# A change to a kernel

A Trainium2 kernel in Tile. Each change is traced through the code before it is run; then its result is given, and at the end why.

## The inputs

From the reference program:

~~~python
D_MODEL = 4096
BATCH = 1
SEQ = 256
DEPTH = 1
MEM_LEN = 256
SWA_HEADS = 16
SWA_KV_HEADS = 4
SWA_HEAD_DIM = 128
WINDOW = 128
BLOCK = 128
M_HEADS = 4
M_QK_DIM = 128
M_V_DIM = 256
M_CHUNK = 128
CONV_WIDTH = 4
X_HEADS = 4
X_HEAD_DIM = 256
NUM_BUCKETS = 32
MAX_DISTANCE = 128
SWA_W = SWA_HEADS * SWA_HEAD_DIM
SWA_KV_W = SWA_KV_HEADS * SWA_HEAD_DIM
M_QK_W = M_HEADS * M_QK_DIM
M_V_W = M_HEADS * M_V_DIM
X_W = X_HEADS * X_HEAD_DIM
MIX_W = SWA_W + M_V_W + X_W
IN_SPLITS = (
    SWA_W, SWA_KV_W, SWA_KV_W, SWA_W,
    M_QK_W, M_QK_W, M_V_W, M_HEADS, M_HEADS, M_V_W, M_V_W,
    X_W, X_W,
)
IN_W = sum(IN_SPLITS)
DEEPNORM_ALPHA = (2.0 * DEPTH) ** 0.25
DEEPNORM_BETA = (8.0 * DEPTH) ** -0.25
LN_EPS = 1e-5
HEAD_NORM_EPS = 1e-6
kernel_name = "hymba_swa_mlstm_memxattn_deepnorm"
_first_inputs = setup_inputs
_narrow_inputs = setup_inputs
~~~

The reference program's inputs, by name, type and shape:

~~~text
x: float32 [1, 256, 4096]
mem: float32 [1, 256, 4096]
w_in: float32 [4096, 11272]
conv_w: float32 [4, 1024]
conv_b: float32 [1024]
b_i: float32 [4]
b_f: float32 [4]
m_norm_g: float32 [1024]
rel_bias: float32 [32, 16]
sinks: float32 [16]
w_mem_kv: float32 [4096, 2048]
w_out: float32 [4096, 4096]
ln_g: float32 [4096]
ln_b: float32 [4096]
~~~

## The kernel

This version passes the check below.

~~~python
import math
from collections import deque
from contextlib import ExitStack
from functools import partial
import concourse.bass as bass
import concourse.tile as tile
from concourse import mybir
from concourse._compat import with_exitstack
F32 = mybir.dt.float32
F32R = mybir.dt.float32r
AF = mybir.ActivationFunctionType
ALU = mybir.AluOpType
AX = mybir.AxisListType
P = 128
D = 4096
T = 256
KT = D // P
NEG = -1.0e30
ALPHA = 2.0 ** 0.25
LN_EPS = 1e-5
HEAD_NORM_EPS = 1e-6
LOOK = 2
HELD = 8
WARM = 2
QS = 128 ** -0.5
XS = 256 ** -0.5
A_Q, A_K, A_V, A_Z = 0, 2048, 2560, 3072
M_Q, M_K, M_V, M_I, M_F, M_O, M_Z = 5120, 5632, 6144, 7168, 7172, 7176, 8200
C_Q, C_Z = 9224, 10248
K_ORDER = list(range(16, 24)) + list(range(24, 32)) + list(range(0, 16))
@with_exitstack
def hybrid_layer(ctx, tc, t, out):
    nc = tc.nc
    PSUM = bass.MemoryType.PSUM
    const = ctx.enter_context(tc.tile_pool(name="const", bufs=1))
    unit = ctx.enter_context(tc.tile_pool(name="unit", bufs=34))
    raws = ctx.enter_context(tc.tile_pool(name="raws", bufs=4))
    his = ctx.enter_context(tc.tile_pool(name="his", bufs=3))
    los = ctx.enter_context(tc.tile_pool(name="los", bufs=3))
    half = ctx.enter_context(tc.tile_pool(name="half", bufs=6))
    quarter = ctx.enter_context(tc.tile_pool(name="quarter", bufs=6))
    small = ctx.enter_context(tc.tile_pool(name="small", bufs=2))
    dram = ctx.enter_context(tc.tile_pool(name="dram", bufs=1, space=bass.MemoryType.DRAM))
    acc = ctx.enter_context(tc.tile_pool(name="acc", bufs=4, space=PSUM))
    att = ctx.enter_context(tc.tile_pool(name="att", bufs=4, space=PSUM))
    def U(name, shape=(P, 4, 256), dt=F32):
        return unit.tile(list(shape), dt, name=name, tag="u")
    def H(name, shape=(P, 2, 256), dt=F32):
        return half.tile(list(shape), dt, name=name, tag="h")
    def Q(name, shape=(P, T), dt=F32):
        return quarter.tile(list(shape), dt, name=name, tag="q")
    def psum(name, shape):
        tl = att.tile([P, 512], F32, name=name, tag="att")
        n = 1
        for s in shape[1:]:
            n *= s
        v = tl[: shape[0], :n]
        if len(shape) == 3:
            v = v.rearrange("p (a b) -> p a b", a=shape[1])
        elif len(shape) == 4:
            v = v.rearrange("p (a b c) -> p a b c", a=shape[1], b=shape[2])
        return v
    wr, wc, wv = t["w_rows"], t["w_cols"], t["w_mv"]
    stream, ready, stages = deque(), deque(), deque()
    clock = [0, 0]
    behind = [None]
    def split(hi, lo, raw):
        nc.scalar.copy(hi, raw)
        nc.vector.tensor_tensor(lo, raw, hi.bitcast(F32), op=ALU.subtract)
    def raw_tile():
        return raws.tile([P, 1024], F32, name="raw", tag="raw")
    def act_tile(c):
        return U(f"act{c}", (P, 2, 2, 256), F32R)
    def load_act(src, dst, c):
        raw = raw_tile()
        nc.sync.dma_start(raw, src[:, c * 1024:(c + 1) * 1024])
        for u in range(2):
            a = act_tile(u)
            split(a[:, :, 0], a[:, :, 1],
                  raw[:, u * 512:(u + 1) * 512].rearrange("p (a b) -> p a b", a=2))
            dst.append(a)
    def w_tiles(pool):
        if pool == "unit":
            return [U(nm, (P, 1024), F32R) for nm in ("hiu", "lou")]
        return [his.tile([P, 1024], F32R, name="hi", tag="hi"),
                los.tile([P, 1024], F32R, name="lo", tag="lo")]
    def load_w(src, shape, pool=""):
        n = shape[0] * shape[1]
        hi, lo = w_tiles(pool)
        raw = raw_tile()
        nc.sync.dma_start(raw[:, :n], src)
        split(hi[:, :n], lo[:, :n], raw[:, :n])
        return [v[:, :n].rearrange("p (a b) -> p a b", a=shape[0]) for v in (hi, lo)]
    def load_first(act, dst, w):
        ra, rw = raw_tile(), raw_tile()
        hi, lo = w_tiles("")
        a = [act_tile(0), act_tile(1)]
        for k in range(4):
            r = ra[:, k * 256:(k + 1) * 256]
            nc.sync.dma_start(r, act[:, k * 256:(k + 1) * 256])
            split(a[k // 2][:, k % 2, 0], a[k // 2][:, k % 2, 1], r)
            if k < 2:
                s = slice(k * 512, (k + 1) * 512)
                nc.sync.dma_start(rw[:, s], w[:, s])
                split(hi[:, s], lo[:, s], rw[:, s])
        dst.extend(a)
        ready.append([v.rearrange("p (a b) -> p a b", a=2) for v in (hi, lo)])
    def fetch(look=LOOK):
        while stream and len(ready) <= look:
            item = stream.popleft()
            if item[0] == "act":
                load_act(*item[1:])
            elif item[0] == "first":
                load_first(*item[1:])
            else:
                ready.append(load_w(*item[1:]))
        return ready.popleft()
    def later(fn, gap=2):
        stages.append((fn, gap, clock[0]))
    def pump():
        clock[0] += 1
        while stages and clock[0] >= stages[0][1] + max(stages[0][2], clock[1]):
            clock[1] = clock[0]
            with tc.issue_after(behind[0].ins):
                stages.popleft()[0]()
    def flush():
        while stages:
            stages.popleft()[0]()
    def act_of(act, k):
        a = act[k // 2]
        return a[:, k % 2, 0], a[:, k % 2, 1]
    def mm3(o, xhl, w, kk, tok, cols, first, last):
        xh, xl = xhl
        wh, wl = w[0][:, kk, cols], w[1][:, kk, cols]
        nc.tensor.matmul(o, xh[:, tok], wh, start=first, stop=False)
        nc.tensor.matmul(o, xh[:, tok], wl, start=False, stop=False)
        behind[0] = nc.tensor.matmul(o, xl[:, tok], wh, start=False, stop=last)
    tiles = [slice(0, P), slice(P, T)]
    def rows_tiles():
        return [acc.tile([P, 512], F32, name=f"rows{i}", tag="acc") for i in range(2)]
    def rows_block(get, ncol):
        ps = rows_tiles()
        for g in range(16):
            w = fetch()
            for kk in range(2):
                n = 2 * g + kk
                for i in range(2):
                    mm3(ps[i][:, :ncol], get(n), w, kk, tiles[i], slice(0, ncol), n == 0, n == KT - 1)
            pump()
        return ps
    def cols_block(act, out):
        ps = acc.tile([P, 2, T], F32, name="cols", tag="acc")
        for g in range(4):
            wh, wl = fetch()
            for kk in range(8):
                k = 8 * g + kk
                a = act[k // 2][:, k % 2]
                nc.tensor.matmul(ps, wh[:, kk], a, start=(k == 0), stop=False)
                behind[0] = nc.tensor.matmul(ps[:, 0], wl[:, kk], a[:, 0], start=False, stop=(k == KT - 1))
            pump()
        low = Q("low")
        nc.scalar.copy(low, ps[:, 1])
        nc.vector.tensor_tensor(out, ps[:, 0], low, op=ALU.add)
        return out
    mem, x = [], []
    mem_k, x_k = partial(act_of, mem), partial(act_of, x)
    def plan_rows(b, n=1):
        stream.extend(("w", wr[bb, g], (2, 512)) for bb in range(b, b + n) for g in range(16))
    def plan_cols(b, n):
        stream.extend(("w", wc[bb, g], (8, P)) for bb in range(b, b + n) for g in range(4))
    stream.append(("first", t["memT"], mem, wr[0, 0]))
    for g in range(1, 16):
        if g % 2 == 0:
            stream.append(("act", t["memT"], mem, g // 2))
        stream.append(("w", wr[0, g], (2, 512)))
    plan_rows(1)
    for j in range(8):
        for g in range(4):
            stream.append(("w", wc[j, g], (8, P)))
            if g == (1 if j == 7 else 0):
                stream.append(("act", t["xT"], x, j))
    plan_cols(8, 8)
    stream.extend(("w", wv[b, g], (2, 344)) for b in range(3) for g in range(16))
    plan_cols(16, 8)
    plan_rows(2, 4)
    plan_cols(24, 4)
    plan_rows(6)
    plan_cols(28, 40)
    plan_rows(7, 7)
    stream.extend(("w", wr[14, g], (2, 512), "unit" if g >= 11 else "") for g in range(16))
    idle = H("idle", (P, 512))
    nc.vector.memset(idle, 0.0)
    ips = psum("idle_ps", (P, 512))
    for _ in range(WARM):
        nc.tensor.matmul(ips, idle[:, :P], idle, start=True, stop=True)
    memv = [[U(f"memv{i}{v}", (P, 1024), F32R) for v in "hl"] for i in range(2)]
    for b in range(2):
        ps = rows_block(mem_k, 512)
        for i in range(2):
            split(*[v[:, b * 512:(b + 1) * 512] for v in memv[i]], ps[i])
    def cload(name, shape, src):
        c = const.tile(list(shape), F32, name=name)
        nc.gpsimd.dma_start(c, src)
        return c
    ident = cload("ident", (P, P), t["ident"])
    causal = cload("causal", (P, P), t["causal"])
    sel = cload("sel", (4, 4, P), t["sel"])
    sink = cload("sink", (P, 16), t["sinks"].partition_broadcast(P))
    convw = cload("convw", (P, 8, 4), t["conv_w"])
    convb = cload("convb", (P, 8), t["conv_b"])
    bi, bf = cload("bi", (4, 1), t["b_i"]), cload("bf", (4, 1), t["b_f"])
    buck = cload("buck", (33, 384), t["buckets"])
    rb = const.tile([33, 16], F32, name="rb")
    nc.gpsimd.dma_start(rb[:32], t["rel_bias"])
    nc.gpsimd.dma_start(rb[32:33], t["neg"])
    ones4 = const.tile([4, P], F32, name="ones4")
    nc.vector.memset(ones4, 1.0)
    bias_d = const.tile([16, 384], F32, name="bias_d")
    bias_dram = [dram.tile([4, P, 384], F32, name=f"bias_dram{g}") for g in range(4)]
    def bias_stage():
        ps = psum("bias_ps", (16, 384))
        nc.tensor.matmul(ps, rb, buck, start=True, stop=True)
        nc.scalar.copy(bias_d, ps)
    def bias_spread(g):
        nc.gpsimd.dma_start(bias_dram[g], bias_d[4 * g:4 * g + 4].unsqueeze(1).to_broadcast([4, P, 384]))
    later(bias_stage)
    for g in range(4):
        later(partial(bias_spread, g), 8)
    def load_bias(g):
        b = U(f"bias{g}")
        src = bass.AP(bias_dram[g].tensor, bias_dram[g].offset + 127,
                      [[383, P], [P * 384, 4], [1, 256]])
        nc.gpsimd.dma_start(b, src)
        return b
    def pair(name, n=4, w=T):
        return [U(f"{name}{v}", (P, n, w), F32R) for v in "hl"]
    def product3(o, lhs, rhs, first=True, last=True):
        nc.tensor.matmul(o, lhs[0], rhs[0], start=first, stop=False)
        nc.tensor.matmul(o, lhs[0], rhs[1], start=False, stop=False)
        nc.tensor.matmul(o, lhs[1], rhs[0], start=False, stop=last)
    memk = [pair(f"memk{i}") for i in range(2)]
    def cols_split(act, dst, j):
        z = cols_block(act, Q("z"))
        split(dst[0][:, j], dst[1][:, j], z)
    for j in range(8):
        cols_split(mem, memk[j // 4], j % 4)
    cq = [pair(f"cq{i}") for i in range(2)]
    co = [U(f"co{i}") for i in range(2)]
    def cross_head(h):
        p, pT = H("c_p"), [H(f"c_pT{v}", dt=F32R) for v in "hl"]
        def scores():
            sc = psum("c_sc", (P, 2, 256))
            for i in range(2):
                for d in range(2):
                    j = 2 * h + d
                    product3(sc[:, i], [v[:, j % 4, i * P:(i + 1) * P] for v in cq[j // 4]],
                             [v[:, j % 4] for v in memk[j // 4]], d == 0, d == 1)
            nm = small.tile([P, 2], F32, name="c_nm")
            nc.vector.tensor_reduce(nm, sc, axis=AX.X, op=ALU.max, negate=True)
            nc.vector.tensor_scalar_mul(nm, nm, XS)
            ssum = small.tile([P, 2], F32, name="c_sum")
            for i in range(2):
                nc.scalar.activation(p[:, i], sc[:, i], AF.Exp, bias=nm[:, i:i + 1], scale=XS,
                                     accum_out=ssum[:, i:i + 1])
            rs = small.tile([P, 2], F32, name="c_rs")
            nc.vector.reciprocal(rs, ssum)
            for i in range(2):
                nc.vector.tensor_scalar_mul(p[:, i], p[:, i], rs[:, i:i + 1])
        def turn():
            tp = psum("c_tp", (P, 2, 2, P))
            for m in range(2):
                for i in range(2):
                    nc.tensor.transpose(tp[:, m, i], p[:, i, m * P:(m + 1) * P], ident)
            split(*[v.rearrange("p a b -> p (a b)") for v in pT], tp.rearrange("p a b c -> p (a b c)"))
        def values():
            o = psum("c_o", (P, 2, 256))
            for d in range(2):
                s = slice(h * 256 + d * P, h * 256 + (d + 1) * P)
                for m in range(2):
                    product3(o[:, d], [v[:, s] for v in memv[m]], [v[:, m] for v in pT], m == 0, m == 1)
            nc.vector.tensor_copy(co[h // 2][:, (h % 2) * 2:(h % 2) * 2 + 2], o)
        later(scores)
        later(turn)
        later(values)
    for j in range(8):
        cols_split(x, cq[j // 4], j % 4)
        if j % 2:
            cross_head(j // 2)
    vext = [U(f"vext{i}", (P, 4, 257)) for i in range(2)]
    gate = [small.tile([P, 8], F32, name=f"gate{i}", bufs=1) for i in range(2)]
    for i in range(2):
        nc.gpsimd.memset(vext[i][:, :, 256:257], 1.0)
    for b in range(3):
        ps = rows_block(x_k, 344)
        lo, hi = b * 344, (b + 1) * 344
        for i in range(2):
            for h in range(4):
                s, e = max(lo, h * 256), min(hi, (h + 1) * 256)
                if s < e:
                    nc.scalar.copy(vext[i][:, h, s - h * 256:e - h * 256], ps[i][:, s - lo:e - lo])
            if b == 2:
                nc.vector.tensor_copy(gate[i], ps[i][:, 336:344])
    g4_units = []
    def g4(name, n=T):
        if n == 1:
            return small.tile([4, 1], F32, name=name, bufs=1)
        k = len(g4_units)
        g4_units.append(U(f"g4_{k // 4}", (4, 4, T)) if k % 4 == 0 else g4_units[k - k % 4])
        return g4_units[k][:, k % 4, :n]
    ig, fg, cc, rr = g4("ig"), g4("fg"), g4("cc"), g4("rr")
    bc, cm, en, mt = g4("bc"), g4("cm"), g4("en"), g4("mt")
    af, ef, uf, lnu = g4("af"), g4("ef"), g4("uf"), g4("lnu")
    ru, logf, inter = g4("ru"), g4("logf"), g4("inter")
    ga, wst, win = small.tile([4, P], F32, name="ga", bufs=1), g4("wst", P), \
        small.tile([4, P], F32, name="win", bufs=1)
    mloc, mnew, nmnew = g4("mloc", 1), g4("mnew", 1), g4("nmnew", 1)
    gcol = small.tile([P, 5, 4], F32, name="gcol", bufs=1)
    dec = U("dec", (P, 4, 2, P))
    def gates_turn():
        gps = psum("g_ps", (4, 2, T))
        for i in range(2):
            for k in range(2):
                nc.tensor.matmul(gps[:, k, i * P:(i + 1) * P], gate[i][:, 4 * k:4 * k + 4], ident,
                                 start=True, stop=True)
        nc.vector.tensor_scalar_add(ig, gps[:, 0], bi)
        nc.vector.tensor_scalar_add(fg, gps[:, 1], bf)
        nc.vector.scalar_tensor_tensor(af, fg, -1.0, fg, op0=ALU.mult, op1=ALU.max)
        nc.scalar.activation(ef, af, AF.Exp, scale=-1.0)
    def gates_u():
        nc.vector.tensor_scalar_add(uf, ef, 1.0)
        nc.scalar.activation(lnu, uf, AF.Ln)
        nc.vector.reciprocal(ru, uf)
        nc.vector.scalar_tensor_tensor(af, uf, 1.0, ef, op0=ALU.subtract, op1=ALU.subtract)
        nc.vector.tensor_tensor(af, af, ru, op=ALU.mult)
    def gates_log():
        nc.vector.tensor_tensor(lnu, lnu, af, op=ALU.subtract)
        nc.vector.scalar_tensor_tensor(logf, fg, 0.0, lnu, op0=ALU.min, op1=ALU.subtract)
        for c in range(2):
            s = slice(c * P, (c + 1) * P)
            nc.vector.tensor_tensor_scan(bc[:, s], ones4, logf[:, s], 0.0, op0=ALU.mult, op1=ALU.add)
        nc.vector.tensor_tensor(cc, ig, bc, op=ALU.subtract)
    def gates_max():
        for c in range(2):
            s = slice(c * P, (c + 1) * P)
            nc.vector.tensor_tensor_scan(cm[:, s], ones4, cc[:, s], -3.0e38, op0=ALU.mult, op1=ALU.max)
        nc.vector.tensor_scalar_add(ga, cc[:, :P], bc[:, P - 1:P])
        nc.vector.tensor_reduce(mloc, ga, axis=AX.X, op=ALU.max)
        nc.vector.tensor_tensor(mnew, mloc, bc[:, P - 1:P], op=ALU.max)
        nc.vector.tensor_scalar_mul(nmnew, mnew, -1.0)
        nc.scalar.activation(wst, ga, AF.Exp, bias=nmnew)
    def gates_exp():
        nc.vector.tensor_copy(inter[:, :P], bc[:, :P])
        nc.vector.tensor_scalar_add(inter[:, P:], bc[:, P:], mnew)
        nc.vector.tensor_tensor(mt, bc, cm, op=ALU.add)
        nc.vector.tensor_tensor(mt, mt, inter, op=ALU.max)
        nc.vector.tensor_tensor(rr, bc, mt, op=ALU.subtract)
        nc.vector.tensor_tensor(win, inter[:, P:], mt[:, P:], op=ALU.subtract)
        nc.scalar.activation(win, win, AF.Exp)
        nc.scalar.activation(en, mt, AF.Exp, scale=-1.0)
    def gates_cols():
        ps = psum("gcol", (P, 5, 4))
        for n, src in enumerate((cc[:, :P], cc[:, P:], en[:, :P], en[:, P:], wst)):
            nc.tensor.matmul(ps[:, n], src, ident[:4, :4], start=True, stop=True)
        nc.vector.tensor_copy(gcol, ps)
    def decay(hp):
        ps = psum("dec_ps", (P, 2, 256))
        for j in range(2):
            nc.tensor.matmul(ps[:, j], sel[:, 2 * hp + j], rr, start=True, stop=True)
        nc.vector.tensor_tensor(
            dec[:, 2 * hp:2 * hp + 2].rearrange("p a b c -> p (a b) c"),
            ps.rearrange("p a (b c) -> p (a b) c", b=2),
            causal.unsqueeze(1).to_broadcast([P, 4, P]), op=ALU.add)
        for h in (2 * hp, 2 * hp + 1):
            for c in range(2):
                nc.scalar.activation(dec[:, h, c], dec[:, h, c], AF.Exp, bias=gcol[:, c, h:h + 1])
    for fn in (gates_turn, gates_u, gates_log, gates_max, gates_exp, gates_cols):
        later(fn, 1)
    for hp in range(2):
        later(partial(decay, hp), 1)
    mq, mk = U("mq"), U("mk")
    for j in range(8):
        xp = Q("xp", (P, 259))
        nc.gpsimd.memset(xp[:, :3], 0.0)
        cols_block(x, xp[:, 3:])
        y = Q("conv")
        nc.vector.tensor_scalar_mul(y, xp[:, 3:259], convw[:, j, 3:4])
        for i in range(3):
            nc.vector.scalar_tensor_tensor(y, xp[:, i:i + T], convw[:, j, i:i + 1], y,
                                           op0=ALU.mult, op1=ALU.add)
        if j < 4:
            nc.scalar.activation(mq[:, j], y, AF.Silu, bias=convb[:, j:j + 1])
        else:
            nc.scalar.activation(y, y, AF.Silu, bias=convb[:, j:j + 1])
            nc.vector.tensor_scalar_mul(mk[:, j - 4], y, QS)
    kt = H("kt", (P, 4, P))
    state = U("state", (P, 4, 257))
    qw = H("qw", (P, 4, P))
    def keys_turn():
        ps = psum("kt_ps", (P, 4, P))
        for h in range(4):
            nc.tensor.transpose(ps[:, h], mk[:, h, :P], ident)
        nc.scalar.copy(kt, ps)
    def state_of(h):
        wvx = Q("wvx", (P, 257))
        nc.vector.tensor_scalar_mul(wvx, vext[0][:, h], gcol[:, 4, h:h + 1])
        def product():
            ps = psum("st_ps", (P, 257))
            nc.tensor.matmul(ps, kt[:, h], wvx, start=True, stop=True)
            nc.scalar.copy(state[:, h], ps)
        return product
    def states(hp):
        fns = [state_of(2 * hp), state_of(2 * hp + 1)]
        stages.appendleft((lambda: [f() for f in fns], 1, clock[0]))
    def weigh_queries():
        ps = psum("wi_ps", (P, 4, P))
        for h in range(4):
            nc.tensor.matmul(ps[:, h], sel[:, h], win, start=True, stop=True)
        nc.vector.tensor_tensor(qw, ps, mq[:, :, P:], op=ALU.mult)
    def m_scores(hp):
        ps = psum("ms_ps", (P, 2, 2, P))
        for j in range(2):
            for c in range(2):
                s = slice(c * P, (c + 1) * P)
                nc.tensor.matmul(ps[:, j, c], mk[:, 2 * hp + j, s], mq[:, 2 * hp + j, s],
                                 start=True, stop=True)
        dv = dec[:, 2 * hp:2 * hp + 2].rearrange("p a b c -> p (a b c)")
        nc.vector.tensor_tensor(dv, ps.rearrange("p a b c -> p (a b c)"), dv, op=ALU.mult)
    later(keys_turn)
    for hp in range(2):
        later(partial(states, hp), 1)
    later(weigh_queries)
    for hp in range(2):
        later(partial(m_scores, hp), 1)
    mo = [U(f"mo{i}") for i in range(2)]
    for b in range(2):
        ps = rows_block(x_k, 512)
        for i in range(2):
            nc.scalar.activation(mo[i][:, 2 * b:2 * b + 2], ps[i].rearrange("p (a b) -> p a b", a=2),
                                 AF.Sigmoid)
    flush()
    mng = U("mng")
    nc.gpsimd.dma_start(mng.rearrange("p a b -> p (a b)"), t["m_norm_g"].partition_broadcast(P))
    mvs = small.tile([P, 2, 2, 2, 2], F32, name="mvs", bufs=1)
    def m_head(i, h):
        ps = psum("mh_ps", (P, 257))
        nc.tensor.matmul(ps, dec[:, h, i], vext[i][:, h], start=True, stop=(i == 0))
        if i == 1:
            nc.tensor.matmul(ps, qw[:, h], state[:, h], start=False, stop=True)
        den = small.tile([P, 1], F32, name="den")
        nc.vector.tensor_scalar(den, ps[:, 256:257], -1.0, gcol[:, 2 + i, h:h + 1],
                                op0=ALU.mult, op1=ALU.max)
        nc.vector.tensor_tensor(den, ps[:, 256:257], den, op=ALU.max)
        nc.vector.reciprocal(den, den)
        nc.vector.scalar_tensor_tensor(mo[i][:, h], ps[:, :256], den, mo[i][:, h],
                                       op0=ALU.mult, op1=ALU.mult)
        st = small.tile([P, 6], F32, name="st")
        nc.vector.bn_stats(st, mo[i][:, h])
        nc.vector.bn_aggr(mvs[:, h // 2, h % 2, i], st)
    def m_norm(hp):
        rstd = rsqrt(nc, small, mvs[:, hp, :, :, 1], HEAD_NORM_EPS, (P, 2, 2))
        for h in (2 * hp, 2 * hp + 1):
            for i in range(2):
                nc.vector.tensor_scalar(mo[i][:, h], mo[i][:, h], mvs[:, hp, h % 2, i, 0:1],
                                        rstd[:, h % 2, i:i + 1], op0=ALU.subtract, op1=ALU.mult)
    mixh, mixl = [None] * 8, [None] * 8
    def mix_unit(c):
        mixh[c], mixl[c] = U(f"mixh{c}", dt=F32R), U(f"mixl{c}", dt=F32R)
    for hp in range(2):
        for h in (2 * hp, 2 * hp + 1):
            for i in range(2):
                later(partial(m_head, i, h), 2 if hp == 0 else 1)
        later(partial(m_norm, hp), 1)
    def m_mix(b, i, z):
        tp = psum("mt_ps", (P, 4, P))
        zf = z.rearrange("p a b -> p (a b)")
        for q in range(4):
            nc.tensor.transpose(tp[:, q], zf[:, q * P:(q + 1) * P], ident)
        hv = mixh[4 + b][:, :, i * P:(i + 1) * P]
        nc.scalar.copy(hv, tp)
        nc.vector.tensor_tensor(mixl[4 + b][:, :, i * P:(i + 1) * P], tp, hv.bitcast(F32),
                                op=ALU.subtract)
    def m_gate(b, ps, i):
        if i == 0:
            mix_unit(4 + b)
        z = H("mz")
        nc.scalar.activation(z, ps[i].rearrange("p (a b) -> p a b", a=2), AF.Silu)
        nc.vector.tensor_tensor(z, z, mng[:, 2 * b:2 * b + 2], op=ALU.mult)
        nc.vector.tensor_tensor(z, z, mo[i][:, 2 * b:2 * b + 2], op=ALU.mult)
        later(partial(m_mix, b, i, z))
    for b in range(2):
        ps = rows_block(x_k, 512)
        for i in range(2):
            later(partial(m_gate, b, ps, i), 1)
    ak = U("ak")
    for j in range(4):
        cols_block(x, ak[:, j])
    flush()
    av = pair("av", 2, 512)
    ps = rows_block(x_k, 512)
    for i in range(2):
        split(av[0][:, i], av[1][:, i], ps[i])
    ao = [None] * 4
    def swa_group(g, aq, bias):
        t0, t1 = H("t0", (P, 4, P)), U("t1")
        pT = [U(f"a_pT{v}", (P, 2, 512), F32R) for v in "hl"]
        pT0 = [H(f"a_pT0{v}", (P, 512), F32R) for v in "hl"]
        nm, se, ssum = (small.tile([P, 2, 4], F32, name=n) for n in ("a_nm", "a_se", "a_sum"))
        def scores():
            ps = psum("a_s0", (P, 4, P))
            for h in range(4):
                nc.tensor.matmul(ps[:, h], aq[:, h, :P], ak[:, g, :P], start=True, stop=True)
            nc.vector.scalar_tensor_tensor(t0, ps, QS, bias[:, :, P:], op0=ALU.mult, op1=ALU.add)
            for hp in range(2):
                ps = psum("a_s1", (P, 2, 256))
                for j in range(2):
                    nc.tensor.matmul(ps[:, j], aq[:, 2 * hp + j, P:], ak[:, g], start=True, stop=True)
                nc.vector.scalar_tensor_tensor(t1[:, 2 * hp:2 * hp + 2], ps, QS,
                                               bias[:, 2 * hp:2 * hp + 2], op0=ALU.mult, op1=ALU.add)
        def exps():
            nc.vector.tensor_reduce(nm[:, 0], t0, axis=AX.X, op=ALU.max, negate=True)
            nc.vector.tensor_reduce(nm[:, 1], t1, axis=AX.X, op=ALU.max, negate=True)
            sk = sink[:, 4 * g:4 * g + 4].unsqueeze(1).to_broadcast([P, 2, 4])
            nc.vector.scalar_tensor_tensor(nm, sk, -1.0, nm, op0=ALU.mult, op1=ALU.min)
            nc.vector.tensor_tensor(se, nm, sk, op=ALU.add)
            nc.scalar.activation(se, se, AF.Exp)
            for h in range(4):
                nc.scalar.activation(t0[:, h], t0[:, h], AF.Exp, bias=nm[:, 0, h:h + 1],
                                     accum_out=ssum[:, 0, h:h + 1])
        def exps1():
            for h in range(4):
                nc.scalar.activation(t1[:, h], t1[:, h], AF.Exp, bias=nm[:, 1, h:h + 1],
                                     accum_out=ssum[:, 1, h:h + 1])
        def norm():
            nc.vector.tensor_tensor(ssum, ssum, se, op=ALU.add)
            nc.vector.reciprocal(ssum, ssum)
            for n, tt in enumerate((t0, t1)):
                for h in range(4):
                    nc.vector.tensor_scalar_mul(tt[:, h], tt[:, h], ssum[:, n, h:h + 1])
        def turn():
            for src, dst in ((t0, pT0), (t1[:, :, :P], [v[:, 0] for v in pT]),
                             (t1[:, :, P:], [v[:, 1] for v in pT])):
                tp = psum("a_tp", (P, 4, P))
                for h in range(4):
                    nc.tensor.transpose(tp[:, h], src[:, h], ident)
                split(*dst, tp.rearrange("p a b -> p (a b)"))
        def values():
            o = ao[g] = U(f"ao{g}")
            vs = [[v[:, kt_, g * P:(g + 1) * P] for v in av] for kt_ in range(2)]
            ps = psum("a_o", (P, 512))
            product3(ps, vs[0], pT0)
            nc.scalar.copy(o[:, :, :P], ps.rearrange("p (a b) -> p a b", a=4))
            ps = psum("a_o", (P, 512))
            for kt_ in range(2):
                product3(ps, vs[kt_], [v[:, kt_] for v in pT], kt_ == 0, kt_ == 1)
            nc.vector.tensor_copy(o[:, :, P:], ps.rearrange("p (a b) -> p a b", a=4))
        for fn, gap in ((scores, 2), (exps, 1), (exps1, 1), (norm, 1), (turn, 1), (values, 2)):
            later(fn, gap)
    for g in range(4):
        bias = load_bias(g)
        aq = U("aq")
        for j in range(4):
            cols_block(x, aq[:, j])
        swa_group(g, aq, bias)
    def gated(o, c, q):
        y = cols_block(x, Q("y"))
        z = Q("z")
        nc.scalar.activation(z, y, AF.Silu)
        nc.vector.tensor_tensor(z, z, o, op=ALU.mult)
        split(mixh[c][:, q], mixl[c][:, q], z)
    for j in range(8):
        if j % 4 == 0:
            mix_unit(6 + j // 4)
        gated(co[j // 4][:, j % 4], 6 + j // 4, j % 4)
    flush()
    for j in range(16):
        if j % 4 == 0:
            mix_unit(j // 4)
        gated(ao[j // 4][:, j % 4], j // 4, j % 4)
    lng, lnb = [], []
    for c in range(4):
        for lst, nm_ in ((lng, "ln_g"), (lnb, "ln_b")):
            u = U(f"{nm_}{c}", (P, 1024))
            nc.gpsimd.dma_start(u, t[nm_][c * 1024:(c + 1) * 1024].partition_broadcast(P))
            lst.append(u)
    def mix_k(n):
        k = K_ORDER[n]
        return mixh[k // 4][:, k % 4], mixl[k // 4][:, k % 4]
    gbs = [H(f"gb{b}", (97, 512), F32R) for b in range(6)]
    gbq = [[Q(f"gb{b}{q}", (97, 256), F32R) for q in range(2)] for b in (6, 7)]
    def gain_rows(b):
        for q in range(2):
            s = slice((b % 2) * 512 + q * 256, (b % 2) * 512 + (q + 1) * 256)
            d = gbs[b][:, q * 256:(q + 1) * 256] if b < 6 else gbq[b - 6][q]
            g, v = lng[b // 2][:, s], lnb[b // 2][:, s]
            nc.scalar.copy(d[:64], g[:64])
            nc.vector.tensor_tensor(d[32:64], g[32:64], d[32:64].bitcast(F32), op=ALU.subtract)
            nc.scalar.copy(d[64:97], v[64:97])
            nc.vector.tensor_tensor(d[96:97], v[96:97], d[96:97].bitcast(F32), op=ALU.subtract)
    cols97 = []
    for i in range(2):
        col = small.tile([P, 97], F32, name=f"col{i}", bufs=1)
        nc.gpsimd.memset(col, 0.0)
        nc.gpsimd.memset(col[:, 64:65], 1.0)
        nc.gpsimd.memset(col[:, 96:97], 1.0)
        cols97.append(col)
    res = []
    stats = [small.tile([P, 8 + i, 6], F32, name=f"stats{i}", bufs=1) for i in range(2)]
    def residual(b, ps, i):
        r = res[b][:, i]
        nc.vector.scalar_tensor_tensor(r, r, ALPHA, ps[i], op0=ALU.mult, op1=ALU.add)
        nc.vector.bn_stats(stats[i][:, b], r)
    def gain(b, i=slice(0, 2)):
        r = res[b][:, i]
        g = lng[b // 2][:, (b % 2) * 512:(b % 2) * 512 + 512]
        if i == slice(0, 2):
            g = g.unsqueeze(1).to_broadcast([P, 2, 512])
        nc.vector.tensor_tensor(r, r, g, op=ALU.mult)
    def load_res(b):
        r = U(f"r{b}", (P, 2, 512))
        nc.sync.dma_start(r.rearrange("p a b -> p (a b)"), t["x_res"][b])
        res.append(r)
    def moments(i):
        mv = small.tile([P, 2], F32, name="mvo")
        nc.vector.bn_aggr(mv, stats[i].rearrange("p a b -> p (a b)"))
        rstd = rsqrt(nc, small, mv[:, 1:2], LN_EPS)
        nb = small.tile([P, 1], F32, name="nb")
        nc.vector.scalar_tensor_tensor(nb, mv[:, 0:1], -1.0, rstd, op0=ALU.mult, op1=ALU.mult)
        nbh = small.tile([P, 1], F32R, name="nbh")
        nc.vector.tensor_copy(nbh, nb)
        col = cols97[i]
        nbf = nbh.bitcast(F32)
        nc.vector.tensor_copy(col[:, 0:33:32], nbf.to_broadcast([P, 2]))
        nc.vector.tensor_scalar(col[:, 1:34:32], nb.to_broadcast([P, 2]), nbf, None, op0=ALU.subtract)
        return rstd, col
    def row_of(col):
        ps = psum("row_ps", (97, P))
        nc.tensor.transpose(ps, col, ident)
        row = small.tile([97, P], F32R, name="row")
        nc.vector.tensor_copy(row, ps)
        return row
    def normed(b, i, rstd, row):
        ps = psum("ln_ps", (P, 512))
        if b < 6:
            nc.tensor.matmul(ps, row, gbs[b], start=True, stop=True)
        else:
            for q in range(2):
                nc.tensor.matmul(ps[:, q * 256:(q + 1) * 256], row, gbq[b - 6][q], start=True, stop=True)
        r = res[b][:, i]
        nc.vector.scalar_tensor_tensor(r, r, rstd, ps, op0=ALU.mult, op1=ALU.add)
        store(b, i)
    def store(b, i):
        nc.sync.dma_start(out[i * P:(i + 1) * P, b * 512:(b + 1) * 512], res[b][:, i])
    for b in range(7):
        load_res(b)
        if b:
            later(partial(gain_rows, b - 1), 4)
        if b == 6:
            later(partial(gain_rows, 6), 4)
            later(partial(gain_rows, 7), 4)
        ps = rows_block(mix_k, 512)
        for i in range(2):
            residual(b, ps, i)
        gain(b)
    load_res(7)
    ps0 = acc.tile([P, 512], F32, name="last0", tag="acc")
    ps1 = [acc.tile([P, 256], F32, name=f"last1{q}", tag="acc") for q in range(2)]
    halves = [slice(0, 256), slice(256, 512)]
    held = []
    for g in range(16):
        w = fetch()
        for kk in range(2):
            n = 2 * g + kk
            mm3(ps0, mix_k(n), w, kk, tiles[0], slice(0, 512), n == 0, n == KT - 1)
            if g < 16 - HELD:
                for q in range(2):
                    mm3(ps1[q], mix_k(n), w, kk, tiles[1], halves[q], n == 0, False)
        if g >= 16 - HELD:
            held.append((g, w))
    residual(7, [ps0], 0)
    gain(7, 0)
    rstd, col = moments(0)
    done = 0
    for q in range(2):
        for g, w in held:
            for kk in range(2):
                n = 2 * g + kk
                mm3(ps1[q], mix_k(n), w, kk, tiles[1], halves[q], False, n == KT - 1)
            if q:
                if done == 0:
                    row = row_of(col)
                while done < 8 and done < 3 + g - held[0][0]:
                    normed(done, 0, rstd, row)
                    done += 1
    with tc.high_priority():
        r = res[7][:, 1]
        for q in range(2):
            s = halves[q]
            nc.vector.scalar_tensor_tensor(r[:, s], r[:, s], ALPHA, ps1[q], op0=ALU.mult, op1=ALU.add)
            nc.vector.bn_stats(stats[1][:, 7 + q], r[:, s])
        rstd, col = moments(1)
        row = row_of(col)
        gain(7, 1)
    for b in range(8):
        normed(b, 1, rstd, row)
def rsqrt(nc, pool, var, eps, shape=(P, 1)):
    v, y, w = (pool.tile(list(shape), F32, name=n) for n in ("rs_v", "rs_y", "rs_w"))
    nc.vector.tensor_scalar_add(v, var, eps)
    nc.scalar.activation(y, v, AF.Sqrt)
    nc.vector.reciprocal(y, y)
    if shape == (P, 1):
        nc.vector.scalar_tensor_tensor(w, y, y, v, op0=ALU.mult, op1=ALU.mult)
    else:
        nc.vector.tensor_tensor(w, y, y, op=ALU.mult)
        nc.vector.tensor_tensor(w, w, v, op=ALU.mult)
    nc.vector.tensor_scalar(w, w, -0.5, 1.5, op0=ALU.mult, op1=ALU.add)
    nc.vector.tensor_tensor(y, y, w, op=ALU.mult)
    return y
def _buckets():
    import numpy as np
    one = np.zeros((33, 384), np.float32)
    for u in range(384):
        dist = 255 - u
        if not 0 <= dist < 128:
            one[32, u] = 1.0
            continue
        if dist < 16:
            b = dist
        else:
            b = 16 + int(np.float32(math.log(dist / 16.0)) / np.float32(math.log(8.0)) * np.float32(16))
        one[min(b, 31), u] = 1.0
    return one
def _layout(a):
    import numpy as np
    a = {k: np.asarray(v) for k, v in a.items()}
    w_in, w_kv, w_out = a["w_in"], a["w_mem_kv"], a["w_out"]
    def rows(w, width):
        n = w.shape[1] // width
        return w.reshape(16, 2, P, n, width).transpose(3, 0, 2, 1, 4).reshape(n, 16, P, 2 * width)
    def cols(w):
        n = w.shape[1] // P
        return w.reshape(4, 8, P, n, P).transpose(3, 0, 2, 1, 4).reshape(n, 4, P, 1024)
    wo = w_out.reshape(KT, P, D)[K_ORDER].reshape(D, D)
    xm = a["x"][0]
    d = {}
    d["w_rows"] = np.concatenate([
        rows(w_kv[:, 1024:], 512), rows(w_in[:, M_O:M_O + 1024], 512), rows(w_in[:, M_Z:M_Z + 1024], 512),
        rows(w_in[:, A_V:A_V + 512], 512), rows(wo, 512)])
    d["w_cols"] = np.concatenate([
        cols(w_kv[:, :1024]), cols(w_in[:, C_Q:C_Q + 1024]), cols(w_in[:, M_Q:M_Q + 1024]),
        cols(w_in[:, A_K:A_K + 512]), cols(w_in[:, A_Q:A_Q + 2048]), cols(w_in[:, C_Z:C_Z + 1024]),
        cols(w_in[:, A_Z:A_Z + 2048])])
    d["w_mv"] = rows(w_in[:, M_V:M_V + 1032], 344)
    for name, v in (("xT", xm), ("memT", a["mem"][0])):
        d[name] = v.T.reshape(KT, P, T).transpose(1, 0, 2).reshape(P, KT * T)
    d["x_res"] = xm.reshape(2, P, 8, 512).transpose(2, 1, 0, 3).reshape(8, P, 1024)
    d["conv_w"] = a["conv_w"].reshape(4, 8, P).transpose(2, 1, 0)
    d["conv_b"] = a["conv_b"].reshape(8, P).T
    d["b_i"], d["b_f"] = a["b_i"].reshape(4, 1), a["b_f"].reshape(4, 1)
    for name in ("m_norm_g", "rel_bias", "sinks", "ln_g", "ln_b"):
        d[name] = a[name]
    d["ident"] = np.eye(P, dtype=np.float32)
    d["causal"] = np.where(np.arange(P)[:, None] > np.arange(P)[None, :], np.float32(NEG), np.float32(0))
    d["sel"] = np.repeat(np.eye(4, dtype=np.float32)[:, :, None], P, axis=2)
    d["buckets"] = _buckets()
    d["neg"] = np.full((1, 16), NEG, np.float32)
    return {k: np.ascontiguousarray(v) for k, v in d.items()}
def kernel(**inputs):
    import concourse.bacc as bacc
    from concourse.bass_utils import run_bass_kernel_spmd
    nc = bacc.Bacc("TRN2", target_bir_lowering=False, num_devices=1)
    arrays, aps = {}, {}
    for name, a in _layout(inputs).items():
        arrays[f"in_{name}"] = a
        aps[name] = nc.dram_tensor(f"in_{name}", a.shape, mybir.dt.from_np(a.dtype), kind="ExternalInput").ap()
    out = nc.dram_tensor("out_y", (T, D), F32, kind="ExternalOutput").ap()
    with tile.TileContext(nc, schedule_with_timeline_sim=True) as tc:
        hybrid_layer(tc, aps, out)
    r = run_bass_kernel_spmd(nc, [arrays], core_ids=[0])
    return r.results[0]["out_y"].reshape(1, T, D)
~~~

## The check

Each version is built for the chip and then run in the instruction-level simulator with its race detector on. The run must end, and the outputs must be finite and agree with the reference within bounds. A version can fail by a data race, a semaphore race, a deadlock, NaN or inf, wrong values, a read of memory that it has not written, or a refusal by the build. The simulator fills memory that was never written with NaN and refuses most reads of bytes that still belong to an earlier tile. Tile gives a tile its slot at its first write; tiles of one tag take their slots in the order in which the code first writes them, while other ready work may be reordered; a deadlock over slots is found when the kernel is built.

## Change 1, to the kernel above

~~~diff
--- before.py
+++ after.py
@@ -773,7 +773,7 @@
         arrays[f"in_{name}"] = a
         aps[name] = nc.dram_tensor(f"in_{name}", a.shape, mybir.dt.from_np(a.dtype), kind="ExternalInput").ap()
     out = nc.dram_tensor("out_y", (T, D), F32, kind="ExternalOutput").ap()
-    with tile.TileContext(nc, schedule_with_timeline_sim=True) as tc:
+    with tile.TileContext(nc, linearize=True) as tc:
         hybrid_layer(tc, aps, out)
     r = run_bass_kernel_spmd(nc, [arrays], core_ids=[0])
     return r.results[0]["out_y"].reshape(1, T, D)
~~~

### Trace

1. The diff has one hunk, in `kernel`: `TileContext(nc, schedule_with_timeline_sim=True)` becomes `TileContext(nc, linearize=True)`. No tile, index, shape, dtype or DMA changes. What changes is the order in which traced instructions are issued, so pool tags are affected, among them `u` (34), `h` (6), `q` (6), `raw` (4), `hi`/`lo` (3 each), `acc` (4), `att` (4). The builder's handling of the flag is not printed. Its name says that instructions stay in one line, in the order traced; the Trainium skill does not say more.

2. Question: does each tag fit its slots in plain traced order, where no later reader can run ahead of a blocked first write? For `hi`/`lo`, `while stream and len(ready) <= look` loads up to three entries. At a steady fetch two are ready and the third is loaded after the previous `w` has had all its matmuls traced. That is three live out of three. In the last block, g = 8, 9, 10 stay held in those three, and g >= 11 goes to `u`. This tag fits.

3. `raw`: `load_first` holds two, and each other load traces its DMA and its `split` together. `acc`: the widest overlap is `m_gate`, where two tiles of z block 0 are still unread while block 1 writes two more, four of four; the gates run at the first pumps of block 1. `att`: the stages traced read each bank before leaving, with at most a few open. These three close in traced order.

4. `u`, first stretch. `act_tile` is `(P, 2, 2, 256)`, holding high and low parts of two k-tiles. With KT = 32, `mem` takes 16 slots. `memv` is `[[U(...) for v in "hl"] for i in range(2)]`, 4 slots, written by the first two `rows_block` calls and read only in `values` of `cross_head`, much later. Live: 20.

5. The column stretch over `mem`, j = 0..7. Each `cols_block(mem, ...)` reads every `act[k // 2]`, k = 0..31, so no `mem` tile can be released before its matmuls of j = 7. Meanwhile the stream puts `("act", t["xT"], x, j)` after the g = 0 weight, adding two `u` tiles per j that live on for the x projections. `memk[0]` adds two after j = 0.

6. First trip: the fetch for w(0,0) has to reach w(0,1) and w(0,2), so x chunk 0 is traced there: 20 + 2 = 22. After j = 0, `memk[0]` makes 24. Middle trip: during j = 3 the fetch for w(3,3) reaches w(4,1) and traces x chunk 4. Live: 16 + 4 + 2 + 10 = 32.

7. At the fetch for w(4,3), ready must reach w(5,1), so x chunk 5 is traced: 34 of 34. Then `cols_block` for j = 4 ends and `split(dst[0][:, j], dst[1][:, j], z)` makes the first write to `memk[1]`. It needs slots 35 and 36. Nothing has been released: `mem` is still read by j = 5, 6, 7; `memv`, `memk[0]` and x have later readers.

8. Can anything free a slot here? The only candidates are `mem` tiles, whose last matmuls in j = 7 are traced after this `split`, and their weights come through scalar and vector splits also traced after it. In traced order those cannot be issued until the `memk[1]` write is. The write waits on the release and the release waits on the write: a cycle.

9. Question: why does the timeline-scheduled version get through the same count? There, other ready work may pass the blocked `split`. z of j = 4, 5, 6, 7 takes four `q` slots with room for `low` in six; weight tiles lie in `hi`/`lo`, and x chunks 6 and 7 wait in two of four `raw` tiles. The j = 7 matmuls then finish and release `mem`. The count above 34 is real, and reordering is what resolves it.

10. Remaining places, briefly: `issue_after` only points back to an already traced matmul, so it agrees with traced order. Data dependences, and so semaphores and values, still come from tile accesses. Neither gives an earlier fault.

11. Forecast: the slot cycle on tag `u` at the first write of `memk[1]` should come first, and it holds on the only order allowed. It should be found at the build as a deadlock. The residual doubt is the meaning of the flag, whose implementation is not printed.

Verdict before the run: it deadlocks (chance of passing: 7 in 100).

### Result

The version deadlocked.

~~~text
DeadlockException: Deadlock detected!
Tile memk1h_808 (needed by I-1328, InstTensorCopy from kernel.py::68) is waiting for a slot of tag 'u' of pool 'unit' (bufs=34); all of that tag's slots are held by act0_102, act0_1090, act0_1193, act0_1297, act0_130, act0_174, act0_218, act0_262, act0_306, act0_350, act0_394, act0_750, act0_883, act0_986, act1_103, act1_1093, act1_1196, act1_1300, act1_133, act1_177, act1_221, act1_265, act1_309, act1_353, act1_397, act1_753, act1_886, act1_989, memk0h_806, memk0l_807, memv0h_92, memv0l_93, memv1h_94, memv1l_95.
If the tiles on a line above must be live at the same time, raise bufs= for their tag or give some of them another tag.
  line 776, in kernel: with tile.TileContext(nc, linearize=True) as tc:
~~~

## Trying a fix

Steps 7 and 8 hold. `memk1h_808` waits at the `split` copy. The 34 holders are 16 `mem` tiles (`act0_102` to `act1_397`), 12 `x` tiles (`act0_750` to `act1_1300`), four `memv` and the `memk0` pair. A repair must leave two slots for `memk1` until the last `mem` reads.

~~~diff
--- before.py
+++ after.py
@@ -178,6 +178,7 @@
         for g in range(4):
             stream.append(("w", wc[j, g], (8, P)))
-            if g == (1 if j == 7 else 0):
+            if j < 5 and g == 0:
                 stream.append(("act", t["xT"], x, j))
+    stream.extend(("act", t["xT"], x, c) for c in range(5, 8))
     plan_cols(8, 8)
     stream.extend(("w", wv[b, g], (2, 344)) for b in range(3) for g in range(16))
~~~

Five x chunks give 16 + 4 + 4 + 10 = 34 with both `memk` pairs. Chunks 5 to 7 are traced at the fetch for w(7,2), after eight `mem` tiles had their last reads: 26 + 6 = 32. All of `x` is listed before `cq` reads it. Later `u` peaks count 33, in `swa_group` overlapping `gated` and at `mix_unit(3)`. The bufs stay, so space does not grow. The main doubt is an effect of `linearize` that the first deadlock hid. Chance of passing: 84 in 100.

The patched version passed the check.

The run confirms that the stream order, held to traced order, was the fault: with `linearize=True` kept, the build finishes and the check passes. The patched version was not run on a chip. It cures the fault, giving up the early tracing of chunks 5 to 7; the first `memk[1]` writes still fill all 34 slots. "Until the last `mem` reads" asks too much: the g = 0 reads of j = 7 already free four tiles. The count of 33 "in `swa_group` overlapping `gated`" is one too high. When the last group's `turn` writes its `pT` pair, the live tiles are 16 of `x`, two of `co`, six of `mixh` and `mixl`, two of `av`, three of `ao`, one `t1` and the two of `pT`, which is 32. The 33 at `mix_unit(3)` stands.

## Why change 1 failed

A tile takes its slot at its first write and gives it back only after its last access. With the instructions held in traced order, a reader traced after a blocked write cannot run to free the slot that the write waits for. That rule comes from Tile's slot allocation together with `linearize=True`. Before the change, the freedom to let other ready work pass the blocked write likely protected the same stream order.

On a chip. The build stops while the instructions are being ordered, so no program exists and nothing reaches a chip.

The trace in hindsight. The forecast was right, and steps 7 and 8 decided it.

Step 6 is false in "so x chunk 0 is traced there": the fetch for the second rows block's last weight already reaches w(0,1), so chunk 0 comes one fetch earlier. The total of 22 stands. Its "After j = 0, `memk[0]` makes 24" is also false: the fetch for w(0,3) reaches w(1,1) and traces x chunk 1 before the first write of `memk[0]`, so that write makes 16 + 4 + 4 + 2 = 26. The 32 at chunk 4 stands.

Step 5 is inexact where it puts every x chunk after the g = 0 weight: for j = 7 the stream as traced puts it after g = 1. Chunk 7 comes after the deadlock, so the forecast is untouched.

Step 4's "read only in `values`" is false: `split` also reads the high tiles back through `hi.bitcast(F32)`.

Steps 1 and 8 rested on a guess at the flag's meaning. The deadlock supports it, and the patched version, which keeps the flag, agrees with it. Step 9's account of the reordering is not run separately.

To carry over. When a change takes away the scheduler's freedom to reorder, recount each tag's live tiles at every first write in traced order, prefetched tiles included, and check that the instructions that release a slot are not placed behind the write that waits for it.
